# A change to a kernel

A Trainium2 kernel in Tile for eight cores. Each change is traced through the code before it is run; then its result is given, and at the end why.

## The inputs

From the reference program:

~~~python
D_MODEL = 2048
BATCH = 1
SEQ = 512
DEPTH = 1
D_MIX = D_MODEL
CHUNK = 128
SGU_GROUPS = 8
SGU_DIM = (D_MIX // 2) // SGU_GROUPS
SGU_WIDTH = SGU_GROUPS * SGU_DIM
HEAD_DIM = 64
N_Q_HEADS = (D_MIX // 2) // HEAD_DIM
N_KV_HEADS = 2
WINDOW = 128
ATTN_WIDTH = N_Q_HEADS * HEAD_DIM
KV_WIDTH = N_KV_HEADS * HEAD_DIM
IN_WIDTH = 2 * SGU_WIDTH + ATTN_WIDTH + 2 * KV_WIDTH
PEER_HEADS = 8
N_KEYS = 128
N_EXPERTS = N_KEYS * N_KEYS
PEER_TOPK = 16
D_QUERY = 256
EXPERT_BLOCK = 128
EPS = 1e-6
kernel_name = "hybrid_gmlp_swa_sink_peer_block"
_first_inputs = setup_float32
_narrow_inputs = setup_float32
_drawn_inputs = setup_float32
def setup_float32(seed: int = 0) -> dict:
    key = jax.random.key(0)
    ks = jax.random.split(key, 16)
    L = DEPTH
    def nrm(k, shape, scale):
        return jax.random.normal(k, shape, jnp.float32) * scale
    return {
        "x": nrm(ks[0], (BATCH, SEQ, D_MODEL), 1.0),
        "norm1_g": 1.0 + nrm(ks[1], (L, D_MODEL), 0.01),
        "w_in": nrm(ks[2], (L, D_MODEL, IN_WIDTH), D_MODEL ** -0.5),
        "sgu_ln_g": 1.0 + nrm(ks[3], (L, SGU_GROUPS, SGU_DIM), 0.01),
        "sgu_ln_b": nrm(ks[4], (L, SGU_GROUPS, SGU_DIM), 0.01),
        "w_spatial": nrm(ks[5], (L, SGU_GROUPS, CHUNK, CHUNK), CHUNK ** -0.5),
        "b_spatial": 1.0 + nrm(ks[6], (L, SGU_GROUPS, CHUNK), 0.01),
        "attn_sinks": nrm(ks[7], (L, N_Q_HEADS), 0.5),
        "w_out": nrm(ks[8], (L, D_MIX, D_MODEL), D_MIX ** -0.5),
        "norm2_g": 1.0 + nrm(ks[9], (L, D_MODEL), 0.01),
        "w_query": nrm(ks[10], (L, D_MODEL, PEER_HEADS * D_QUERY), D_MODEL ** -0.5),
        "sub_keys": nrm(ks[11], (L, 2, N_KEYS, D_QUERY // 2), (D_QUERY // 2) ** -0.5),
        "expert_down": nrm(ks[12], (L, N_EXPERTS, D_MODEL), D_MODEL ** -0.5),
        "expert_up": nrm(ks[13], (L, N_EXPERTS, D_MODEL), PEER_HEADS ** -0.5),
        "norm_f_g": 1.0 + nrm(ks[14], (D_MODEL,), 0.01),
    }
def setup_float32(seed=0):
    import zlib
    import numpy as np
    out = dict(_first_inputs(seed))
    spreads = {}
    factors = {}
    for name, (base, spread) in spreads.items():
        noise = np.random.default_rng([zlib.crc32(name.encode()), seed]).standard_normal(out[name].shape)
        drawn = base * np.exp(spread * noise) if base else spread * noise
        out[name] = __import__('jax').numpy.asarray(drawn.astype(out[name].dtype))
    for name, factor in factors.items():
        out[name] = (out[name] * factor).astype(out[name].dtype)
    return out
def setup_float32(seed=0):
    out = dict(_narrow_inputs(seed))
    wider = {'norm1_g': 4.32,
     'sgu_ln_g': 7.29,
     'sgu_ln_b': 7.58,
     'b_spatial': 5.83,
     'attn_sinks': 11.51,
     'norm2_g': 3.79,
     'norm_f_g': 6.27}
    for name, times in wider.items():
        mean = out[name].mean()
        out[name] = (mean + times * (out[name] - mean)).astype(out[name].dtype)
    return out
def setup_float32(seed=0):
    import zlib
    import numpy as np
    out = dict(_drawn_inputs(seed))
    spreads = {}
    factors = {}
    for name, (base, spread) in spreads.items():
        noise = np.random.default_rng([zlib.crc32(name.encode()), seed]).standard_normal(out[name].shape)
        drawn = base * np.exp(spread * noise) if base else spread * noise
        out[name] = __import__('jax').numpy.asarray(drawn.astype(out[name].dtype))
    for name, factor in factors.items():
        out[name] = (out[name] * factor).astype(out[name].dtype)
    return out
def setup_inputs():
    return {k: jnp.asarray(v).astype(jnp.bfloat16) for k, v in setup_float32(0).items()}
~~~

## The kernel

This version passes the check below. Parts that the changes do not touch are left out, as marked.

~~~python
from contextlib import ExitStack
import concourse.bass as bass
import concourse.tile as tile
from concourse import mybir
BF = mybir.dt.bfloat16
F32 = mybir.dt.float32
U32 = mybir.dt.uint32
ALU = mybir.AluOpType
ACTF = mybir.ActivationFunctionType
AX = mybir.AxisListType
ALL = ("core_a", "core_b", "hbm")
GROUPS = [list(range(8))]
EPS = 1e-6
NEG = -1e30
MARK = -3e38
def input_shard_spec():
    return {
        "sgu_ln_g": (None, ALL, None),
        "sgu_ln_b": (None, ALL, None),
        "w_spatial": (None, ALL, None, None),
        "b_spatial": (None, ALL, None),
        "attn_sinks": (None, ALL),
        "w_out": (None, None, ALL),
        "norm2_g": (None, ALL),
        "w_query": (None, None, ALL),
        "expert_down": (None, ALL, None),
        "expert_up": (None, ALL, None),
    }
def kernel(tc, ins, outs):
    nc = tc.nc
    out = outs[0]
    x = ins["x"][0]
    w_in = ins["w_in"][0]
    w_out = ins["w_out"][0]
    wq_d = ins["w_query"][0]
    down_d = ins["expert_down"][0]
# ... lines 37 to 39 left out
    with es:
# ... lines 41 to 43 left out
        P = es.enter_context(tc.sbuf_pool(name="persist", bufs=1))
        PS = es.enter_context(tc.psum_pool(name="ps", bufs=1))
        def pg(shape=(128, 512), dt=F32, name="pg"):
            return PS.tile(list(shape), dt, name=name, tag="g", bufs=4)
        def pt(shape=(128, 1024), dt=BF, name="pt"):
            return PS.tile(list(shape), dt, name=name, tag="t", bufs=2)
        def pd(shape=(128, 1024), dt=BF, name="pd"):
            return PS.tile(list(shape), dt, name=name, tag="d", bufs=2)
        ident = P.tile([128, 128], BF, name="ident")
        blk1 = P.tile([128, 128], BF, name="blk1")
        half = P.tile([128, 1], F32, name="half")
        dT = [P.tile([128, 16, 128], BF, name=f"dT{i}") for i in range(16)]
        h2T = [P.tile([128, 8, 512], BF, name=f"h2T{d}") for d in range(2)]
        x2 = P.tile([128, 4, 256], BF, name="x2")
        gf = P.tile([128, 256], BF, name="gf")
        skT = P.tile([128, 2, 128], BF, name="skT")
        qTr = P.tile([128, 2, 512], BF, name="qTr")
        rbc2 = P.tile([128, 512], BF, name="rbc2")
        xt = P.tile([128, 4, 256], BF, name="xt")
        xr = P.tile([128, 2, 512], BF, name="xr")
        p1 = ExitStack()
        A = p1.enter_context(tc.sbuf_pool(name="p1", bufs=1))
        gsm = A.tile([16, 128], BF, name="gsm")
        wsp = A.tile([128, 128], BF, name="wsp")
        g2s = A.tile([2, 128], BF, name="g2s")
        bsp = A.tile([1, 128], BF, name="bsp")
        snk = A.tile([128, 2], BF, name="snk")
        lng = A.tile([128, 2, 128], BF, name="lng")
        sk = A.tile([128, 2, 128], BF, name="sk")
        wo = A.tile([128, 16, 256], BF, name="wo")
        xo = A.tile([128, 4, 256], BF, name="xo")
        wq = A.tile([128, 16, 256], BF, name="wq")
        dns = []
        dn_pool = []
        def load_dn():
            i = len(dns)
            if 3 <= i < 6:
                dn = dn_pool[0].tile([128, 2048], BF, name=f"dnx{i}")
            else:
                dn = P.tile([128, 2048], BF, name="dn", tag="dn", bufs=3)
            nc.sync.dma_start(out=dn[:], in_=down_d[128 * i:128 * (i + 1), :])
            dns.append(dn)
        dpn = [0]
        def dpx(n, engs="a"):
            for _ in range(n):
                if dpn[0] >= 32:
                    return
                i, hf = divmod(dpn[0], 2)
                dpn[0] += 1
                while len(dns) < min(16, i + (6 if i < 3 else 3)):
                    load_dn()
                tp = pd(name="dp")
                for k in range(8):
                    kk = hf * 8 + k
                    nc.tensor.transpose(tp[:, 128 * k:128 * (k + 1)], dns[i][:, 128 * kk:128 * (kk + 1)], ident[:])
                dst = dT[i][:, 8 * hf:8 * hf + 8, :].rearrange("p k e -> p (k e)")
                if engs[dpn[0] % len(engs)] == "a":
                    nc.scalar.copy(dst, tp[:])
                else:
                    nc.vector.tensor_copy(dst, tp[:])
        onef = A.tile([128, 128], F32, name="onef")
        oneb = A.tile([128, 128], BF, name="oneb")
        identf = A.tile([128, 128], F32, name="identf")
        mask = A.tile([128, 2, 256], BF, name="mask")
        kz = [A.tile([128, 512], BF, name=f"kz{h}") for h in range(2)]
        io_p = A.tile([128, 128], mybir.dt.int32, name="io_p")
        io_f = A.tile([128, 128], F32, name="io_f")
        g1T = A.tile([128, 16], F32, name="g1T")
        ss = A.tile([128, 4], F32, name="ss")
        rstd = A.tile([128, 4], F32, name="rstd")
        dg = A.tile([128, 4, 128], F32, name="dg")
        rbc1 = A.tile([128, 512], F32, name="rbc1")
        g2T = A.tile([128, 2], F32, name="g2T")
        wspT = A.tile([128, 128], BF, name="wspT")
        snf = A.tile([128, 2], F32, name="snf")
        vk = A.tile([128, 4, 192], BF, name="vk")
        vg = A.tile([128, 4, 128], BF, name="vg")
        qT = A.tile([128, 512], BF, name="qT")
        ut = A.tile([128, 512], BF, name="ut")
        uT = A.tile([128, 512], BF, name="uT")
        mx = A.tile([128, 2, 2, 2], F32, name="mx")
        nmx = A.tile([128, 2, 2, 2], F32, name="nmx")
        esk = A.tile([128, 2, 2, 2], F32, name="esk")
        den = A.tile([128, 2, 2, 2], F32, name="den")
        bst = A.tile([128, 4, 6], F32, name="bst")
        mv = A.tile([128, 4, 2], F32, name="mv")
        rs = A.tile([128, 4], F32, name="rs")
        vr = A.tile([128, 4], F32, name="vr")
        nmr = A.tile([128, 4], F32, name="nmr")
        vn = A.tile([128, 4, 128], BF, name="vn")
        aT = A.tile([128, 512], BF, name="aT")
        p0 = ExitStack()
        A0 = p0.enter_context(tc.sbuf_pool(name="p0", bufs=1))
        xs = [A0.tile([128, 2048], BF, name="xs", tag="xs", bufs=4) for _ in range(4)]
        CH = ((0, 4), (4, 8), (8, 16))
        wi = [A0.tile([128, b - a, 512], BF, name=f"wi{a}") for a, b in CH]
        junk = A0.tile([128, 2048], BF, name="junk")
        xT = A0.tile([128, 16, 512], BF, name="xT")
        w_v = w_in.rearrange("(k p) c -> p k c", p=128)
        nc.scalar.dma_start(out=gsm[:], in_=ins["norm1_g"][0].rearrange("(k p) -> k p", p=128))
        def load_x(T):
            nc.sync.dma_start(out=xs[T][:], in_=x[128 * T:128 * (T + 1), :])
        load_x(0)
        load_x(1)
        for c in range(3):
            if c == 1:
                load_x(2)
                load_x(3)
            ks = slice(*CH[c])
            for o, n, src in ((128, 128, pid * 128 + 1024), (256, 128, pid * 128 + 2048), (0, 128, pid * 128),
                              (384, 64, (pid // 4) * 64 + 3072), (448, 64, (pid // 4) * 64 + 3200)):
                nc.sync.dma_start(out=wi[c][:, :, o:o + n], in_=w_v[:, ks, bass.ds(src, n)])
        nc.sync.dma_start(out=wo[:], in_=w_out.rearrange("(k p) n -> p k n", p=128))
        nc.sync.dma_start(out=xo[:], in_=x[:, bass.ds(pid * 256, 256)].rearrange("(t p) n -> p t n", p=128))
        for _ in range(3):
            load_dn()
        nc.sync.dma_start(out=wq[:], in_=wq_d.rearrange("(k p) c -> p k c", p=128))
        zero = A.tile([128, 512], BF, name="zero")
        nc.vector.memset(zero[:], 0.0)
        nc.gpsimd.memset(ident[:], 1.0)
        nc.gpsimd.affine_select(out=ident[:], in_=ident[:], compare_op=ALU.is_equal, fill=0.0,
                                base=0, pattern=[[-1, 128]], channel_multiplier=1)
        nc.gpsimd.dma_start(out=wsp[:], in_=ins["w_spatial"][0, 0])
        nc.gpsimd.dma_start(out=g2s[:], in_=ins["norm2_g"][0].rearrange("(k p) -> k p", p=128))
        nc.gpsimd.dma_start(out=bsp[:], in_=ins["b_spatial"][0])
        nc.gpsimd.dma_start(out=snk[:], in_=ins["attn_sinks"][:].to_broadcast([128, 2]))
        nc.gpsimd.dma_start(out=lng[:, 0, :], in_=ins["sgu_ln_g"][0].to_broadcast([128, 128]))
        nc.gpsimd.dma_start(out=lng[:, 1, :], in_=ins["sgu_ln_b"][0].to_broadcast([128, 128]))
        nc.gpsimd.dma_start(out=sk[:], in_=ins["sub_keys"][0].rearrange("s k d -> k s d"))
        nc.gpsimd.memset(onef[:], 1.0)
        nc.gpsimd.memset(half[:], -0.5)
# ... lines 175 to 189 left out
        gfl = ins["norm_f_g"].rearrange("(c n) -> c n", c=8).unsqueeze(1).to_broadcast([8, 16, 256])
        def rsqrt(dst, src, scale):
            nc.gpsimd.tensor_scalar(out=dst, in0=src, scalar1=scale, scalar2=EPS, op0=ALU.mult, op1=ALU.add)
            nc.gpsimd.tensor_tensor(out=dst, in0=dst, in1=half[:, 0:1].to_broadcast([128, dst.shape[-1]]), op=ALU.pow)
        def keep_warm(n, warm=None):
            if warm is None:
                warm = pd((128, 512), F32, name="warm")
            for _ in range(n):
                nc.tensor.matmul(warm[:], zero[:, 0:128], zero[:], start=True, stop=True)
# ... lines 199 to 202 left out
        def xpose(T):
            for hf in range(2):
                tp = pt() if hf == 0 else pd()
                for k in range(8):
                    kk = hf * 8 + k
                    nc.tensor.transpose(tp[:, 128 * k:128 * (k + 1)], xs[T][:, 128 * kk:128 * (kk + 1)], ident[:])
                dst = xT[:, hf * 8:hf * 8 + 8, 128 * T:128 * (T + 1)]
                src = tp[:].rearrange("p (k t) -> p k t", k=8)
                nc.vector.tensor_tensor(out=dst, in0=src, op=ALU.mult,
                                        in1=g1T[:, 8 * hf:8 * hf + 8].unsqueeze(2).to_broadcast([128, 8, 128]))
            nc.scalar.activation(out=junk[:], in_=xs[T][:], func=ACTF.Square, accum_out=ss[:, T:T + 1])
# ... lines 214 to 216 left out
        def proj(c, p):
            cs = slice(256 * p, 256 * p + 256)
            for k in range(4):
                kk = 4 * c + k
                wk_ = wi[min(c, 2)][:, kk - CH[min(c, 2)][0], :]
                wvk = wk_.rearrange("p (m z c) -> p m z c", m=2, z=2)
                f = dict(start=(kk == 0 and p == 0), stop=(kk == 15 and p == 1))
                for b in range(2):
                    T = 2 * p + b
                    nc.tensor.matmul(zn[p][:, b, :], xT[:, kk, 128 * T:128 * (T + 1)], wvk[:, :, 1, :],
                                     start=(kk == 0 and b == 0), stop=(kk == 15 and b == 1))
                nc.tensor.matmul(zq[:, cs], wk_[:, 256:384], xT[:, kk, cs], **f)
                nc.tensor.matmul(zu[:, cs], wk_[:, 0:128], xT[:, kk, cs], **f)
        xpose(0)
        xpose(1)
# ... lines 232 to 235 left out
        proj(1, 0)
        proj(1, 1)
        smq = pt(name="smq")
        nc.tensor.transpose(smq[:, 0:2], g2s[:], ident[0:2, 0:2])
        nc.tensor.transpose(smq[:, 128:256], wsp[:], ident[:])
        nc.tensor.transpose(smq[:, 256:384], sk[:, 0, :], ident[:])
        nc.tensor.transpose(smq[:, 384:512], sk[:, 1, :], ident[:])
        nc.vector.tensor_copy(g2T[:], smq[:, 0:2])
        nc.vector.tensor_copy(wspT[:], smq[:, 128:256])
        nc.vector.tensor_copy(skT[:].rearrange("p a b -> p (a b)"), smq[:, 256:512])
        nc.vector.tensor_scalar(out=snf[:], in0=snk[:], scalar1=8.0, scalar2=None, op0=ALU.mult)
        proj(2, 0)
        proj(2, 1)
        rsqrt(rstd[:], ss[:], 1.0 / 2048)
        nc.vector.tensor_tensor(out=dg[:], in0=identf[:].unsqueeze(1).to_broadcast([128, 4, 128]),
                                in1=rstd[:].unsqueeze(2).to_broadcast([128, 4, 128]), op=ALU.mult)
        rbp = pt((128, 512), F32, name="rbp")
        nc.tensor.matmul(rbp[:], onef[:], dg[:].rearrange("p a b -> p (a b)"), start=True, stop=True)
        nc.scalar.copy(rbc1[:], rbp[:])
        proj(3, 0)
        def kk_evac(T):
            nc.vector.tensor_scalar(out=vk[:, T, 64:192].rearrange("p (r c) -> p r c", r=2),
                                    in0=zn[T // 2][:, T % 2, 128:192].unsqueeze(1).to_broadcast([128, 2, 64]),
                                    scalar1=rstd[:, T:T + 1], scalar2=None, op0=ALU.mult)
        def vv_evac(T):
            nc.vector.tensor_scalar(out=vk[:, T, 0:64], in0=zn[T // 2][:, T % 2, 192:256], scalar1=rstd[:, T:T + 1],
                                    scalar2=None, op0=ALU.mult)
        def vg_evac(T):
            nc.scalar.activation(out=vg[:, T, :], in_=zn[T // 2][:, T % 2, 0:128], func=ACTF.Gelu, scale=rstd[:, T:T + 1])
        def stats(T):
            nc.vector.bn_stats(out=bst[:, T, :], in_=vg[:, T, :])
            nc.vector.bn_aggr(out=mv[:, T, :], in_=bst[:, T, :])
# ... lines 268 to 281 left out
        for T in range(4):
# ... lines 283 to 292 left out
        for T in range(4):
# ... lines 294 to 296 left out
        nc.gpsimd.tensor_tensor(out=vn[:], in0=vn[:], in1=lng[:, 1, :].unsqueeze(1).to_broadcast([128, 4, 128]), op=ALU.add)
        nc.vector.tensor_tensor(out=ut[:], in0=zu[:], in1=rbc1[:], op=ALU.mult)
        nc.scalar.activation(out=uT[:], in_=ut[:], func=ACTF.Gelu)
        vv_evac(2)
        vv_evac(3)
# ... lines 302 to 304 left out
        aTf = A0.tile([128, 8, 512], BF, name="aTf")
        bTf = A0.tile([128, 8, 512], BF, name="bTf")
        sq8 = A0.tile([8, 512], F32, name="sq8")
        C1 = ExitStack()
        cc = C1.enter_context(tc.collective(replica_groups=GROUPS, sems=5,
                                            shared_outs=[aTf[:], bTf[:], sq8[:], h2T[0][:], h2T[1][:]]))
        dn_pool.append(A0)
        for _ in range(3):
            load_dn()
        sk8 = snf[:].unsqueeze(2).to_broadcast([128, 2, 2])
        pb = [A0.tile([128, 2, 2, 256], BF, name=f"pb{p}") for p in range(2)]
        scs = []
        for p in range(2):
            for h in range(2):
                sc = pg((128, 2, 256), name="sc")
                mk = mask[:] if p == 0 else mask[:, 1, :].unsqueeze(1).to_broadcast([128, 2, 256])
                nc.tensor.matmul(sc[:], ident[:], mk, start=True, stop=False)
                for b in range(2):
                    T = 2 * p + b
                    lo = 128 if T == 0 else 0
                    nc.tensor.matmul(sc[:, b, lo:256], qT[:, 128 * T:128 * (T + 1)],
                                     kz[h][:, 128 * T - 128 + lo:128 * T + 128], start=False, stop=(b == 1))
                scs.append(sc)
        for p in range(2):
            for h in range(2):
                nc.vector.tensor_reduce(out=mx[:, p, h, :], in_=scs[2 * p + h][:], axis=AX.X, op=ALU.max)
            nc.vector.tensor_tensor(out=mx[:, p], in0=mx[:, p], in1=sk8, op=ALU.max)
            nc.vector.tensor_scalar(out=nmx[:, p], in0=mx[:, p], scalar1=-0.125, scalar2=None, op0=ALU.mult)
            nc.vector.tensor_tensor(out=esk[:, p], in0=sk8, in1=mx[:, p], op=ALU.subtract)
            for h in range(2):
                for b in range(2):
                    nc.scalar.activation(out=pb[p][:, h, b, :], in_=scs[2 * p + h][:, b, :], func=ACTF.Exp, scale=0.125,
                                         bias=nmx[:, p, h, b:b + 1], accum_out=den[:, p, h, b:b + 1])
            nc.scalar.activation(out=esk[:, p], in_=esk[:, p], func=ACTF.Exp, scale=0.125)
        keep_warm(8)
        bT = A0.tile([128, 512], BF, name="bT")
        def att_den(p):
            nc.vector.tensor_tensor(out=den[:, p], in0=den[:, p], in1=esk[:, p], op=ALU.add)
            nc.vector.reciprocal(den[:, p], den[:, p])
        def scale_probs(p, h, b):
            nc.vector.tensor_scalar(out=pb[p][:, h, b, :], in0=pb[p][:, h, b, :], scalar1=den[:, p, h, b:b + 1],
                                    scalar2=None, op0=ALU.mult)
        def att_norm(p, scale=True):
            tpp = pt((128, 2, 2, 2, 128), name="tpp")
            for h in range(2):
                for b in range(2):
                    if scale:
                        scale_probs(p, h, b)
                    for s in range(2):
                        nc.tensor.transpose(tpp[:, h, b, s, :], pb[p][:, h, b, 128 * s:128 * (s + 1)], ident[:])
            return tpp
        def att_evac(tpp):
            pT = A0.tile([128, 2, 2, 2, 128], BF, name="pT", tag="pT", bufs=2)
            nc.vector.tensor_copy(pT[:, 0], tpp[:, 0])
            nc.scalar.copy(pT[:, 1], tpp[:, 1])
            return pT
        def att_out(p, pT):
            ob = pt((128, 256), F32, name="ob")
            for h in range(2):
                for b in range(2):
                    T = 2 * p + b
                    ss_ = [1] if T == 0 else [0, 1]
                    for s in ss_:
                        nc.tensor.matmul(ob[64 * h:64 * h + 64, 128 * b:128 * (b + 1)], vk[:, T - 1 + s, 0:64],
                                         pT[:, h, b, s, :], start=(s == ss_[0]), stop=(s == 1))
            nc.vector.tensor_copy(bT[:, 256 * p:256 * (p + 1)], ob[:])
# ... lines 371 to 374 left out
        for T in range(4):
            nc.tensor.matmul(sp[:, 128 * T:128 * (T + 1)], vn[:, T, :], wspT[:], start=False, stop=(T == 3))
        pT0 = A0.tile([128, 2, 2, 2, 128], BF, name="pT", tag="pT", bufs=2)
        nc.scalar.copy(pT0[:, 1], tpp0[:, 1])
        att_den(1)
        for h in range(2):
            for b in range(2):
                scale_probs(1, h, b)
        nc.vector.tensor_tensor(out=aT[:], in0=sp[:], in1=uT[:], op=ALU.mult)
        ia = cc.remote_dma_broadcast_einops(aTf[:], aT[:], remote_sem=cc.sems[0], repeat="R p x -> S p R x")
        cc.wait_inc(cc.sems[0], ia, acquire=[aTf[:]])
        nc.vector.tensor_copy(pT0[:, 0], tpp0[:, 0])
        tpp1 = att_norm(1, False)
        att_out(0, pT0)
        pT1 = att_evac(tpp1)
        att_out(1, pT1)
        ib = cc.remote_dma_broadcast_einops(bTf[:], bT[:], remote_sem=cc.sems[1], repeat="R p x -> S p R x")
        cc.wait_inc(cc.sems[1], ib, acquire=[bTf[:]])
        dpx(6, "va")
        h2l = A0.tile([128, 2, 512], BF, name="h2l")
        x2q = A0.tile([128, 2, 512], BF, name="x2q")
        ssr = A0.tile([1, 512], F32, name="ssr")
        xps = [pg(name=f"xp{d}") for d in range(2)]
        for d in range(2):
            ds = slice(128 * d, 128 * (d + 1))
            for k in range(8):
                nc.tensor.matmul(xps[d][:], wo[:, k, ds], aTf[:, k, :], start=(k == 0), stop=False)
            for T in range(4):
                nc.tensor.matmul(xps[d][:, 128 * T:128 * (T + 1)], xo[:, T, ds], ident[:], start=False, stop=False)
        for d in range(2):
            ds = slice(128 * d, 128 * (d + 1))
            for k in range(8):
                nc.tensor.matmul(xps[d][:], wo[:, 8 + k, ds], bTf[:, k, :], start=False, stop=(k == 7))
            nc.vector.tensor_scalar(out=h2l[:, d, :], in0=xps[d][:], scalar1=g2T[:, d:d + 1], scalar2=None, op0=ALU.mult)
            nc.scalar.activation(out=x2q[:, d, :], in_=xps[d][:], func=ACTF.Square)
            ih = cc.remote_dma_broadcast_einops(h2T[d][:], h2l[:, d, :], remote_sem=cc.sems[2 + d],
                                                repeat="R p x -> S p R x")
            cc.wait_inc(cc.sems[2 + d], ih, acquire=[h2T[d][:]])
        for d in range(2):
            nc.scalar.copy(xr[:, d, :], xps[d][:])
        dpx(2, "va")
        ssp = pt((1, 512), F32, name="ssp")
        for d in range(2):
            nc.tensor.matmul(ssp[:], oneb[:, 0:1], x2q[:, d, :], start=(d == 0), stop=(d == 1))
        nc.vector.tensor_copy(ssr[:], ssp[:])
        isq = cc.remote_dma_broadcast_einops(sq8[:], ssr[:], remote_sem=cc.sems[4], repeat="R p x -> S (R p) x")
        cc.wait_inc(cc.sems[4], isq, acquire=[sq8[:]])
        dpx(4, "va")
        qps = [pg(name=f"qp{s}") for s in range(2)]
        def q_half(d, r0=0, r1=8):
            for r in range(r0, r1):
                for s in range(2):
                    nc.tensor.matmul(qps[s][:], wq[:, 2 * r + d, 128 * s:128 * (s + 1)], h2T[d][:, r, :],
                                     start=(d == 0 and r == 0), stop=(d == 1 and r == 7))
        q_half(0)
        r2p = pt((128, 4), F32, name="r2p")
        for T in range(4):
            nc.tensor.matmul(r2p[:, T:T + 1], sq8[:, 128 * T:128 * (T + 1)], onef[0:8, 0:1], start=True, stop=True)
        r2c = A0.tile([128, 4], F32, name="r2c")
        dg2 = A0.tile([128, 4, 128], F32, name="dg2")
        nc.vector.tensor_copy(r2c[:], r2p[:])
        rsqrt(r2c[:], r2c[:], 1.0 / 2048)
        nc.vector.tensor_tensor(out=dg2[:], in0=identf[:].unsqueeze(1).to_broadcast([128, 4, 128]),
                                in1=r2c[:].unsqueeze(2).to_broadcast([128, 4, 128]), op=ALU.mult)
        q_half(1, 0, 5)
        rb2 = pt((128, 512), F32, name="rb2")
        nc.tensor.matmul(rb2[:], onef[:], dg2[:].rearrange("p a b -> p (a b)"), start=True, stop=True)
        nc.scalar.copy(rbc2[:], rb2[:])
        q_half(1, 5, 8)
        for d in range(2):
            for r in range(8):
                nc.vector.tensor_tensor(out=h2T[d][:, r, :], in0=h2T[d][:, r, :], in1=rbc2[:], op=ALU.mult)
        for s in range(2):
            nc.vector.tensor_tensor(out=qTr[:, s, :], in0=qps[s][:], in1=rbc2[:], op=ALU.mult)
        dp0 = pg(name="dpm")
        def down_tile(i, dp):
            for d in range(2):
                if i > 0:
                    dpx(1)
                for r in range(8):
                    nc.tensor.matmul(dp[:], dT[i][:, 2 * r + d, :], h2T[d][:, r, :],
                                     start=(d == 0 and r == 0), stop=(d == 1 and r == 7))
        down_tile(0, dp0)
        for T in range(4):
            xtp = pt((128, 256), name="xtp")
            for d in range(2):
                nc.tensor.transpose(xtp[:, 128 * d:128 * (d + 1)], xr[:, d, 128 * T:128 * (T + 1)], ident[:])
            nc.scalar.copy(xt[:, T, :], xtp[:])
        C1.close()
        order.close()
        es.enter_context(tc.manual_schedule(engines={mybir.EngineType.PE, mybir.EngineType.SP}))
# ... lines 466 to 469 left out
        p0.close()
        p1.close()
        B = es.enter_context(tc.sbuf_pool(name="p2", bufs=1))
        io_j = B.tile([128, 128], F32, name="io_j")
        iota = B.tile([128, 128, 8], BF, name="iota")
        nc.gpsimd.iota(io_j[:], pattern=[[1, 128]], base=0, channel_multiplier=0, allow_small_or_imprecise_dtypes=True)
        nc.gpsimd.tensor_copy(iota[:], io_j[:].unsqueeze(2).to_broadcast([128, 128, 8]))
        io16 = io_j[:, 0:16]
        rcv = [B.tile([16, 8, 48], BF, name=f"rcv{q}") for q in range(4)]
        Gr = [B.tile([128, 8, 16, 16], BF, name=f"Gr{q}") for q in range(4)]
        C2 = ExitStack()
        cc = C2.enter_context(tc.collective(replica_groups=GROUPS, sems=9,
                                            shared_outs=[x2[:]] + [t[:] for t in rcv] + [t[:] for t in Gr]))
        IJWs = []
        def route_p(q):
            rc3 = B.tile([16, 3, 8, 16], BF, name="rc3", tag="rc3", bufs=2)
            nc.vector.tensor_copy(rc3[:], rcv[q][:].rearrange("t r (c k) -> t c r k", c=3))
            ptr = pt((128, 3, 16), name="ptr")
            for c in range(3):
                nc.tensor.transpose(ptr[:, c, :], rc3[:, c].rearrange("t r k -> t (r k)"), ident[0:16, 0:16])
            IJW = B.tile([128, 3, 16], BF, name="IJW", tag="IJW", bufs=4)
            nc.vector.tensor_copy(IJW[:], ptr[:])
            IJWs.append(IJW)
        Gss = {}
        def route_g(q, tb):
            IJW = IJWs[q]
            if tb == 0:
                Gss[q] = B.tile([128, 8, 16, 16], BF, name="Gs", tag="Gs", bufs=2)
            Gs = Gss[q]
            oA = B.tile([128, 128, 8], BF, name="oA", tag="oA", bufs=2)
            oB = B.tile([128, 128, 8], BF, name="oB", tag="oB", bufs=2)
            def bc(c):
                return IJW[:, c, 8 * tb:8 * tb + 8].unsqueeze(1).to_broadcast([128, 128, 8])
# ... lines 503 to 513 left out
            if tb == 0:
                return
            ig = cc.remote_dma_broadcast_einops(Gr[q][:].rearrange("p r i t -> p r (i t)"),
                                                Gs[:].rearrange("p s i t -> p s (i t)"),
                                                remote_sem=cc.sems[4 + q], rearrange="R p S x -> S p R x")
            cc.wait_inc(cc.sems[4 + q], ig, acquire=[Gr[q][:]])
        ix2 = cc.remote_dma_broadcast_einops(x2[:].rearrange("p q n -> p (q n)"), xt[:].rearrange("p q n -> p (q n)"),
                                             remote_sem=cc.sems[8], rearrange="R (S i) x -> S (R i) x", sizes=dict(i=16))
        cc.wait_inc(cc.sems[8], ix2, acquire=[x2[:]])
        ssb = B.tile([128, 4, 256], F32, name="ssb")
        for q in range(4):
            rsp = pt((128, 256), F32, name="rsp")
            for s in range(2):
                nc.tensor.matmul(rsp[:, 128 * s:128 * (s + 1)], qTr[:, s, 128 * q:128 * (q + 1)], skT[:, s, :],
                                 start=True, stop=True)
            nc.scalar.copy(ssb[:, q, :], rsp[:])
        for q in range(4):
            v = B.tile([128, 2, 16], F32, name="v", tag="v", bufs=2)
            ix = B.tile([128, 2, 16], U32, name="ix", tag="ix", bufs=2)
            ixf = B.tile([128, 2, 16], F32, name="ixf", tag="ixf", bufs=2)
            for s in range(2):
                sv = ssb[:, q, 128 * s:128 * (s + 1)]
                wk = B.tile([128, 128], F32, name="wk", tag="wk", bufs=2)
# ... lines 537 to 542 left out
            cd = B.tile([128, 16, 16], F32, name="cd", tag="cd", bufs=2)
            cw = B.tile([128, 256], F32, name="cw", tag="cw", bufs=1)
# ... lines 545 to 547 left out
            tv = B.tile([128, 16], F32, name="tv", tag="tv", bufs=2)
            ti = B.tile([128, 16], U32, name="ti", tag="ti", bufs=2)
# ... lines 550 to 554 left out
            ab = B.tile([128, 2, 16], U32, name="ab", tag="ab", bufs=2)
            abf = B.tile([128, 2, 16], F32, name="abf", tag="abf", bufs=2)
# ... lines 557 to 559 left out
            pk = B.tile([128, 3, 16], BF, name="pk", tag="pk", bufs=2)
            ef = B.tile([128, 2, 16], F32, name="ef", tag="ef", bufs=2)
            for s in range(2):
                oh = B.tile([128, 16, 16], F32, name="oh", tag="oh", bufs=1)
# ... lines 564 to 569 left out
            nm = B.tile([128, 1], F32, name="nm", tag="nm", bufs=2)
            zs = B.tile([128, 1], F32, name="zs", tag="zs", bufs=2)
            nc.vector.tensor_scalar(out=nm[:], in0=tv[:, 0:1], scalar1=-1.0, scalar2=None, op0=ALU.mult)
            nc.scalar.activation(out=tv[:], in_=tv[:], func=ACTF.Exp, bias=nm[:], accum_out=zs[:])
            nc.vector.reciprocal(zs[:], zs[:])
            nc.vector.tensor_scalar(out=pk[:, 2, :], in0=tv[:], scalar1=zs[:], scalar2=None, op0=ALU.mult)
            iq = cc.remote_dma_broadcast_einops(rcv[q][:], pk[:].rearrange("p a b -> p (a b)"), remote_sem=cc.sems[q],
                                                rearrange="R (S i) x -> S i R x", sizes=dict(i=16))
            cc.wait_inc(cc.sems[q], iq, acquire=[rcv[q][:]])
        up = [B.tile([128, 2048], BF, name=f"up{i}") for i in range(8)]
        up = [u[:] for u in up] + [dT[i][:].rearrange("p k e -> p (k e)") for i in range(8)]
        def load_up(i):
            nc.sync.dma_start(out=up[i], in_=up_d[128 * i:128 * (i + 1), :])
        gat = B.tile([128, 4, 16, 128], BF, name="gat")
        for i in range(16):
            if i in (5, 6, 8, 9):
                route_p((5, 6, 8, 9).index(i))
            if 7 <= i < 15:
                route_g((i - 7) // 2, (i - 7) % 2)
            if i > 0:
                dp = pg(name="dpm")
                down_tile(i, dp)
            else:
                dp = dp0
            nc.scalar.activation(out=gat[:, :, i, :], in_=dp[:].rearrange("p (q t) -> p q t", q=4), func=ACTF.Gelu)
            if i >= 4:
                load_up(i - 4)
            if i >= 12:
                load_up(i)
        C2.close()
        for q in range(4):
            for i0, i1 in ((0, 8), (8, 12), (12, 15), (15, 16)) if q == 0 else ((0, 16),):
                gv = gat[:, q, i0:i1].rearrange("p i (r t) -> p i r t", r=8)
                nc.vector.tensor_tensor(out=gv, in0=gv, in1=Gr[q][:, :, i0:i1].rearrange("p r i t -> p i r t"), op=ALU.mult)
        y2 = B.tile([128, 4, 256], BF, name="y2")
        epst = B.tile([128, 1], F32, name="epst")
        nc.gpsimd.memset(epst[:], EPS)
        def gemm_up(q, banks, ns, i0, i1):
            for i in range(i0, i1):
                for n in ns:
                    nc.tensor.matmul(banks[n][:], gat[:, q, i, :], up[i][:, 512 * n:512 * (n + 1)],
                                     start=(i == 0), stop=(i == 15))
        def reduce_out(q, banks, ns):
# ... lines 613 to 621 left out
            with tc.collective(replica_groups=GROUPS, shared_outs=[y2[:]], shared_ins=[ys[:, c0:c1]], sems=1) as cc:
                inc = cc.remote_dma_broadcast_einops(y2[pr, q, :], ys[:, c0:c1], remote_sem=cc.sems[0],
                                                     reduce="R (S i) (c n) -> S (c i) n", op=ALU.add,
                                                     sizes=dict(i=16, c=nch))
                cc.wait_inc(cc.sems[0], inc, acquire=[y2[pr, q, :]], acquire_for_writing=[ys[:, c0:c1]])
        def finish_tile(q, sb):
            fg = dT[12 + q][:].rearrange("p k e -> p (k e)")
            x3 = B.tile([128, 256], F32, name="x3", tag="x3", bufs=2)
            s3 = B.tile([128, 1], F32, name="s3", tag="s3", bufs=2)
            s3b = B.tile([128, 1], BF, name="s3b", tag="s3b", bufs=2)
            jk3 = B.tile([128, 256], BF, name="jk3", tag="jk3", bufs=2)
            fo = B.tile([128, 256], BF, name="fo", tag="fo", bufs=2)
# ... lines 634 to 641 left out
            with tc.collective(replica_groups=GROUPS, shared_outs=[fg], sems=1) as cc:
                inc = cc.remote_dma_broadcast_einops(fg, fo[:], remote_sem=cc.sems[0],
                                                     repeat="R (c i) n -> S (R i) (c n)", sizes=dict(i=16, c=8))
                cc.wait_inc(cc.sems[0], inc, acquire=[fg])
            nc.sync.dma_start(out=out[0, 128 * q:128 * (q + 1), :], in_=fg)
        def banks_for(q):
            return [pg(name="yb") if q % 2 == 0 else (pt if n % 2 == 0 else pd)((128, 512), F32, name="yb2")
                    for n in range(4)]
# ... lines 650 to 667 left out
~~~

## The check

Each version is built for the chip and then run in the instruction-level simulator with its race detector on. The run must end, and the outputs must be finite and agree with the reference within bounds. A version can fail by a data race, a semaphore race, a deadlock, NaN or inf, wrong values, a read of memory that it has not written, or a refusal by the build. The simulator fills memory that was never written with NaN and refuses most reads of bytes that still belong to an earlier tile. Tile gives a tile its slot at its first write; tiles of one tag take their slots in the order in which the code first writes them, while other ready work may be reordered; a deadlock over slots is found when the kernel is built.

## Change 1, to the kernel above

~~~diff
--- before.py
+++ after.py
@@ -13,6 +13,7 @@
 EPS = 1e-6
 NEG = -1e30
 MARK = -3e38
+ON_PE = (0, 1, 5)
 def input_shard_spec():
     return {
         "sgu_ln_g": (None, ALL, None),
@@ -65,7 +66,7 @@
         A = p1.enter_context(tc.sbuf_pool(name="p1", bufs=1))
         gsm = A.tile([16, 128], BF, name="gsm")
         wsp = A.tile([128, 128], BF, name="wsp")
-        g2s = A.tile([2, 128], BF, name="g2s")
+        g2s = A.tile([1, 256], BF, name="g2s")
         bsp = A.tile([1, 128], BF, name="bsp")
         snk = A.tile([128, 2], BF, name="snk")
         lng = A.tile([128, 2, 128], BF, name="lng")
@@ -81,26 +82,30 @@
                 dn = dn_pool[0].tile([128, 2048], BF, name=f"dnx{i}")
             else:
                 dn = P.tile([128, 2048], BF, name="dn", tag="dn", bufs=3)
-            nc.sync.dma_start(out=dn[:], in_=down_d[128 * i:128 * (i + 1), :])
+            src = down_d[128 * i:128 * (i + 1), :]
+            if i in ON_PE:
+                nc.sync.dma_start(out=dn[:], in_=src)
+            else:
+                nc.sync.dma_start(out=dn[:].rearrange("(g a) (e c) -> g a e c", g=4, e=4),
+                                  in_=src.rearrange("(e a) (g c) -> g a e c", e=4, g=4))
             dns.append(dn)
-        dpn = [0]
-        def dpx(n, engs="a"):
-            for _ in range(n):
-                if dpn[0] >= 32:
-                    return
-                i, hf = divmod(dpn[0], 2)
-                dpn[0] += 1
-                while len(dns) < min(16, i + (6 if i < 3 else 3)):
-                    load_dn()
-                tp = pd(name="dp")
-                for k in range(8):
-                    kk = hf * 8 + k
-                    nc.tensor.transpose(tp[:, 128 * k:128 * (k + 1)], dns[i][:, 128 * kk:128 * (kk + 1)], ident[:])
-                dst = dT[i][:, 8 * hf:8 * hf + 8, :].rearrange("p k e -> p (k e)")
-                if engs[dpn[0] % len(engs)] == "a":
-                    nc.scalar.copy(dst, tp[:])
-                else:
-                    nc.vector.tensor_copy(dst, tp[:])
+        def dp_pe(i, hf):
+            tp = pd(name="dp")
+            v = dns[i][:].rearrange("e (p k) -> e k p", k=16)
+            for k in range(8):
+                nc.tensor.transpose(tp[:, 128 * k:128 * (k + 1)], v[:, 8 * hf + k], ident[:])
+            return i, hf, tp
+        def dp_ev(st, eng="a"):
+            i, hf, tp = st
+            dst = dT[i][:, 8 * hf:8 * hf + 8, :].rearrange("p k e -> p (k e)")
+            if eng == "a":
+                nc.scalar.copy(dst, tp[:])
+            else:
+                nc.vector.tensor_copy(dst, tp[:])
+        def dpv(i, hf):
+            v = dns[i][:].rearrange("p (e b k) -> p k e b", e=4, k=16)
+            nc.vector.transpose(dT[i][:, 8 * hf:8 * hf + 8, :].rearrange("p k (e a) -> p k e a", e=4),
+                                v[:, 8 * hf:8 * hf + 8])
         onef = A.tile([128, 128], F32, name="onef")
         oneb = A.tile([128, 128], BF, name="oneb")
         identf = A.tile([128, 128], F32, name="identf")
@@ -157,14 +162,14 @@
         nc.sync.dma_start(out=xo[:], in_=x[:, bass.ds(pid * 256, 256)].rearrange("(t p) n -> p t n", p=128))
         for _ in range(3):
             load_dn()
-        nc.sync.dma_start(out=wq[:], in_=wq_d.rearrange("(k p) c -> p k c", p=128))
+        nc.sync.dma_start(out=wq[:], in_=wq_d.rearrange("(p k) c -> p k c", k=16))
         zero = A.tile([128, 512], BF, name="zero")
         nc.vector.memset(zero[:], 0.0)
         nc.gpsimd.memset(ident[:], 1.0)
         nc.gpsimd.affine_select(out=ident[:], in_=ident[:], compare_op=ALU.is_equal, fill=0.0,
                                 base=0, pattern=[[-1, 128]], channel_multiplier=1)
         nc.gpsimd.dma_start(out=wsp[:], in_=ins["w_spatial"][0, 0])
-        nc.gpsimd.dma_start(out=g2s[:], in_=ins["norm2_g"][0].rearrange("(k p) -> k p", p=128))
+        nc.gpsimd.dma_start(out=g2s[:], in_=ins["norm2_g"][:])
         nc.gpsimd.dma_start(out=bsp[:], in_=ins["b_spatial"][0])
         nc.gpsimd.dma_start(out=snk[:], in_=ins["attn_sinks"][:].to_broadcast([128, 2]))
         nc.gpsimd.dma_start(out=lng[:, 0, :], in_=ins["sgu_ln_g"][0].to_broadcast([128, 128]))
@@ -236,11 +241,12 @@
         proj(1, 0)
         proj(1, 1)
         smq = pt(name="smq")
-        nc.tensor.transpose(smq[:, 0:2], g2s[:], ident[0:2, 0:2])
+        for d in range(2):
+            nc.tensor.transpose(smq[:, 2 * d:2 * d + 1], g2s[:].rearrange("o (p d) -> o d p", d=2)[:, d], ident[0:1, 0:1])
         nc.tensor.transpose(smq[:, 128:256], wsp[:], ident[:])
         nc.tensor.transpose(smq[:, 256:384], sk[:, 0, :], ident[:])
         nc.tensor.transpose(smq[:, 384:512], sk[:, 1, :], ident[:])
-        nc.vector.tensor_copy(g2T[:], smq[:, 0:2])
+        nc.vector.tensor_copy(g2T[:], smq[:, 0:4:2])
         nc.vector.tensor_copy(wspT[:], smq[:, 128:256])
         nc.vector.tensor_copy(skT[:].rearrange("p a b -> p (a b)"), smq[:, 256:512])
         nc.vector.tensor_scalar(out=snf[:], in0=snk[:], scalar1=8.0, scalar2=None, op0=ALU.mult)
@@ -309,7 +315,7 @@
         cc = C1.enter_context(tc.collective(replica_groups=GROUPS, sems=5,
                                             shared_outs=[aTf[:], bTf[:], sq8[:], h2T[0][:], h2T[1][:]]))
         dn_pool.append(A0)
-        for _ in range(3):
+        for _ in range(4):
             load_dn()
         sk8 = snf[:].unsqueeze(2).to_broadcast([128, 2, 2])
         pb = [A0.tile([128, 2, 2, 256], BF, name=f"pb{p}") for p in range(2)]
@@ -336,7 +342,8 @@
                     nc.scalar.activation(out=pb[p][:, h, b, :], in_=scs[2 * p + h][:, b, :], func=ACTF.Exp, scale=0.125,
                                          bias=nmx[:, p, h, b:b + 1], accum_out=den[:, p, h, b:b + 1])
             nc.scalar.activation(out=esk[:, p], in_=esk[:, p], func=ACTF.Exp, scale=0.125)
-        keep_warm(8)
+        keep_warm(4)
+        d0 = [dp_pe(0, 0), dp_pe(0, 1)]
         bT = A0.tile([128, 512], BF, name="bT")
         def att_den(p):
             nc.vector.tensor_tensor(out=den[:, p], in0=den[:, p], in1=esk[:, p], op=ALU.add)
@@ -387,39 +394,59 @@
         tpp1 = att_norm(1, False)
         att_out(0, pT0)
         pT1 = att_evac(tpp1)
+        dp_ev(d0[0])
+        dp_ev(d0[1])
         att_out(1, pT1)
         ib = cc.remote_dma_broadcast_einops(bTf[:], bT[:], remote_sem=cc.sems[1], repeat="R p x -> S p R x")
         cc.wait_inc(cc.sems[1], ib, acquire=[bTf[:]])
-        dpx(6, "va")
+        d1 = [dp_pe(1, 0), dp_pe(1, 1)]
+        load_dn()
+        dp_ev(d1[0])
+        dp_ev(d1[1])
+        for i in (2, 3, 4):
+            dpv(i, 0)
+            dpv(i, 1)
+        load_dn()
         h2l = A0.tile([128, 2, 512], BF, name="h2l")
         x2q = A0.tile([128, 2, 512], BF, name="x2q")
         ssr = A0.tile([1, 512], F32, name="ssr")
         xps = [pg(name=f"xp{d}") for d in range(2)]
         for d in range(2):
-            ds = slice(128 * d, 128 * (d + 1))
+            ds = slice(d, 256, 2)
             for k in range(8):
                 nc.tensor.matmul(xps[d][:], wo[:, k, ds], aTf[:, k, :], start=(k == 0), stop=False)
             for T in range(4):
                 nc.tensor.matmul(xps[d][:, 128 * T:128 * (T + 1)], xo[:, T, ds], ident[:], start=False, stop=False)
         for d in range(2):
-            ds = slice(128 * d, 128 * (d + 1))
+            ds = slice(d, 256, 2)
             for k in range(8):
                 nc.tensor.matmul(xps[d][:], wo[:, 8 + k, ds], bTf[:, k, :], start=False, stop=(k == 7))
             nc.vector.tensor_scalar(out=h2l[:, d, :], in0=xps[d][:], scalar1=g2T[:, d:d + 1], scalar2=None, op0=ALU.mult)
             nc.scalar.activation(out=x2q[:, d, :], in_=xps[d][:], func=ACTF.Square)
-            ih = cc.remote_dma_broadcast_einops(h2T[d][:], h2l[:, d, :], remote_sem=cc.sems[2 + d],
-                                                repeat="R p x -> S p R x")
+            ih = cc.remote_dma_broadcast_einops(h2T[d][:].rearrange("p c x -> p (c x)"), h2l[:, d, :],
+                                                remote_sem=cc.sems[2 + d], repeat="R (i c) x -> S (R i) (c x)",
+                                                sizes=dict(i=16, c=8))
             cc.wait_inc(cc.sems[2 + d], ih, acquire=[h2T[d][:]])
         for d in range(2):
             nc.scalar.copy(xr[:, d, :], xps[d][:])
-        dpx(2, "va")
         ssp = pt((1, 512), F32, name="ssp")
         for d in range(2):
             nc.tensor.matmul(ssp[:], oneb[:, 0:1], x2q[:, d, :], start=(d == 0), stop=(d == 1))
         nc.vector.tensor_copy(ssr[:], ssp[:])
         isq = cc.remote_dma_broadcast_einops(sq8[:], ssr[:], remote_sem=cc.sems[4], repeat="R p x -> S (R p) x")
         cc.wait_inc(cc.sems[4], isq, acquire=[sq8[:]])
-        dpx(4, "va")
+        d5 = [dp_pe(5, 0), dp_pe(5, 1)]
+        dp_ev(d5[0])
+        dp_ev(d5[1])
+        for T in range(4):
+            xtp = pt((128, 256), name="xtp")
+            for d in range(2):
+                nc.tensor.transpose(xtp[:, 128 * d:128 * (d + 1)], xr[:, d, 128 * T:128 * (T + 1)], ident[:])
+            nc.scalar.copy(xt[:, T, :].rearrange("p (m d) -> p d m", d=2), xtp[:].rearrange("p (d m) -> p d m", d=2))
+        for i in (6, 7):
+            dpv(i, 0)
+            dpv(i, 1)
+            load_dn()
         qps = [pg(name=f"qp{s}") for s in range(2)]
         def q_half(d, r0=0, r1=8):
             for r in range(r0, r1):
@@ -427,6 +454,7 @@
                     nc.tensor.matmul(qps[s][:], wq[:, 2 * r + d, 128 * s:128 * (s + 1)], h2T[d][:, r, :],
                                      start=(d == 0 and r == 0), stop=(d == 1 and r == 7))
         q_half(0)
+        q_half(1, 0, 2)
         r2p = pt((128, 4), F32, name="r2p")
         for T in range(4):
             nc.tensor.matmul(r2p[:, T:T + 1], sq8[:, 128 * T:128 * (T + 1)], onef[0:8, 0:1], start=True, stop=True)
@@ -436,30 +464,22 @@
         rsqrt(r2c[:], r2c[:], 1.0 / 2048)
         nc.vector.tensor_tensor(out=dg2[:], in0=identf[:].unsqueeze(1).to_broadcast([128, 4, 128]),
                                 in1=r2c[:].unsqueeze(2).to_broadcast([128, 4, 128]), op=ALU.mult)
-        q_half(1, 0, 5)
+        q_half(1, 2, 8)
         rb2 = pt((128, 512), F32, name="rb2")
         nc.tensor.matmul(rb2[:], onef[:], dg2[:].rearrange("p a b -> p (a b)"), start=True, stop=True)
         nc.scalar.copy(rbc2[:], rb2[:])
-        q_half(1, 5, 8)
-        for d in range(2):
-            for r in range(8):
-                nc.vector.tensor_tensor(out=h2T[d][:, r, :], in0=h2T[d][:, r, :], in1=rbc2[:], op=ALU.mult)
         for s in range(2):
             nc.vector.tensor_tensor(out=qTr[:, s, :], in0=qps[s][:], in1=rbc2[:], op=ALU.mult)
         dp0 = pg(name="dpm")
         def down_tile(i, dp):
             for d in range(2):
-                if i > 0:
-                    dpx(1)
                 for r in range(8):
                     nc.tensor.matmul(dp[:], dT[i][:, 2 * r + d, :], h2T[d][:, r, :],
                                      start=(d == 0 and r == 0), stop=(d == 1 and r == 7))
         down_tile(0, dp0)
-        for T in range(4):
-            xtp = pt((128, 256), name="xtp")
-            for d in range(2):
-                nc.tensor.transpose(xtp[:, 128 * d:128 * (d + 1)], xr[:, d, 128 * T:128 * (T + 1)], ident[:])
-            nc.scalar.copy(xt[:, T, :], xtp[:])
+        for d in range(2):
+            for r in range(8):
+                nc.vector.tensor_tensor(out=h2T[d][:, r, :], in0=h2T[d][:, r, :], in1=rbc2[:], op=ALU.mult)
         C1.close()
         order.close()
         es.enter_context(tc.manual_schedule(engines={mybir.EngineType.PE, mybir.EngineType.SP}))
@@ -470,6 +490,10 @@
         p0.close()
         p1.close()
         B = es.enter_context(tc.sbuf_pool(name="p2", bufs=1))
+        gat = B.tile([128, 4, 16, 128], BF, name="gat")
+        u0 = B.tile([128, 512], F32, name="u0")
+        nc.vector.tensor_tensor(out=u0[:], in0=dp0[:], in1=rbc2[:], op=ALU.mult)
+        nc.scalar.activation(out=gat[:, :, 0, :], in_=u0[:].rearrange("p (q t) -> p q t", q=4), func=ACTF.Gelu)
         io_j = B.tile([128, 128], F32, name="io_j")
         iota = B.tile([128, 128, 8], BF, name="iota")
         nc.gpsimd.iota(io_j[:], pattern=[[1, 128]], base=0, channel_multiplier=0, allow_small_or_imprecise_dtypes=True)
@@ -527,7 +551,14 @@
                 nc.tensor.matmul(rsp[:, 128 * s:128 * (s + 1)], qTr[:, s, 128 * q:128 * (q + 1)], skT[:, s, :],
                                  start=True, stop=True)
             nc.scalar.copy(ssb[:, q, :], rsp[:])
+        def expand(i):
+            while len(dns) <= i:
+                load_dn()
+            dpv(i, 0)
+            dpv(i, 1)
         for q in range(4):
+            if q in (2, 3):
+                expand(6 + q)
             v = B.tile([128, 2, 16], F32, name="v", tag="v", bufs=2)
             ix = B.tile([128, 2, 16], U32, name="ix", tag="ix", bufs=2)
             ixf = B.tile([128, 2, 16], F32, name="ixf", tag="ixf", bufs=2)
@@ -580,7 +611,6 @@
         up = [u[:] for u in up] + [dT[i][:].rearrange("p k e -> p (k e)") for i in range(8)]
         def load_up(i):
             nc.sync.dma_start(out=up[i], in_=up_d[128 * i:128 * (i + 1), :])
-        gat = B.tile([128, 4, 16, 128], BF, name="gat")
         for i in range(16):
             if i in (5, 6, 8, 9):
                 route_p((5, 6, 8, 9).index(i))
@@ -589,9 +619,9 @@
             if i > 0:
                 dp = pg(name="dpm")
                 down_tile(i, dp)
-            else:
-                dp = dp0
-            nc.scalar.activation(out=gat[:, :, i, :], in_=dp[:].rearrange("p (q t) -> p q t", q=4), func=ACTF.Gelu)
+                nc.scalar.activation(out=gat[:, :, i, :], in_=dp[:].rearrange("p (q t) -> p q t", q=4), func=ACTF.Gelu)
+            if 4 <= i < 10:
+                expand(i + 6)
             if i >= 4:
                 load_up(i - 4)
             if i >= 12:
~~~

### Trace

1. The diff in order.
 - `ON_PE = (0, 1, 5)`; `g2s` becomes [1, 256].
 - `load_dn`: for blocks outside `ON_PE` a blocked DMA into `dn` (tag "dn", 3 slots, or `dnx3..5`).
 - `dpx` splits into `dp_pe` (PSUM tag "d"), `dp_ev` and `dpv` (VectorE 32×32 transpose).
 - `wq` and `g2s` DMAs use a new order; `smq` takes two one-column transposes; `g2T` reads columns 0 and 2.
 - Four early loads replace three; `keep_warm(4)`; `d0` is held in both "d" slots; then `d1`, `dpv` 2 to 4, two loads.
 - `ds = slice(d, 256, 2)`; the `h2T` broadcast pattern changes; `d5`; `xtp` moves up; `dpv` 6 and 7.
 - `q_half` is split differently; `h2T` scaling moves behind `down_tile(0)`; `u0` and `gat` are new at the start of `B`; `expand` makes blocks 8 to 15.

2. Which model index does each operand carry? On core R, `xps[d]` row m is column 256R + 2m + d. The broadcast `R (i c) x -> S (R i) (c x)` sends m = 8i + c to partition 16R + i, slot c. With p = 16R + i, the index is 16p + 2c + d. `wq` loaded as `(p k) c` holds index 16p + k, used at k = 2r + d. These agree. For m = 127, d = 1, R = 7: i = 15, c = 7, p = 127, k = 15, index 2047.

3. `dp_pe`: `e (p k) -> e k p` transposes to dT[p, k, e] = down[e, 16p + k], agreeing with step 2. The half hf = 1 writes k 8 to 15.

4. `dpv`: the load gives dn[32g + a, 512e + c] = down[32e + a, 512g + c]. With c = 16b + k, the block transpose swaps a and b inside quadrant g, so dT[32g + b, k, 32e + a] = down[32e + a, 16(32g + b) + k], the same layout. Three free dims and a bf16 SBUF operand on each side fit VectorE, whose transpose the Trainium skill's VectorE page describes as a grid of independent 32×32 blocks. That is exactly the form used.

5. Does the SBUF side of that load mis-address? `dn[:].rearrange("(g a) (e c) -> g a e c", g=4, e=4)` has g stepping 32 rows and a stepping one. The Trainium skill's DMA page warns that a later dim stepping partitions is mis-addressed. Here g and a are adjacent in order, so together they are a single step of one row with count 128, and e and c likewise merge to 2048 contiguous elements. The destination stream is the plain tile in its own order; only the DRAM side is permuted. It is correct when reduced to that form; whether the builder always reduces it is not printed. This stays a residual risk.

6. Slots of "dn". Blocks 0, 1, 2 fill three slots; 3, 4, 5 go to `A0`. Block 6 is now traced before `dp_pe(0, *)`, the last readers of block 0. Is that a cycle? As data and slots those PE transposes need only block 0, `ident` and the "d" slots, none of which waits for block 6; the next SP load (7) is traced after `d1`. Even with SP in order there is no cycle. Then 7 takes 1's slot, 8 takes 2's after `dpv(2)`, 9 takes 6's, 10 takes 7's. `expand(11)` loads into 8's slot after `expand(8)`; 15 uses 12's after `expand(12)` at i = 6. All readers precede.

7. PSUM tag "d": `d0` occupies both slots until two `dp_ev` copies, traced after `att_evac(tpp1)`. Printed allocations between are "t" tiles (`tpp`, `ob`). The allocation of `sp` is in left-out lines. The copies themselves need only the `d0` transposes as data. `d1` and `d5` follow matching evacuations. No printed line closes a cycle.

8. `smq`: the PSUM page says that a 2-byte transpose with an odd count zeroes the next half-word. Outputs at columns 0 and 2 zero columns 1 and 3, which nothing reads; `smq[:, 0:4:2]` reads 0 and 2. Both starts are 4-byte aligned. g2T[m, d] = norm2_g[2m + d], matching `ds`.

9. Scaling. `down_tile(0)` reads unscaled `h2T`; `u0 = dp0 * rbc2` restores the per-token factor before Gelu. `h2T` is multiplied afterwards and Tile orders the write behind the matmul reads; tiles 1 to 15 see scaled data. `u0` takes one PSUM input and one SBUF input, legal on VectorE. `q_half` uses unscaled `h2T` and `qTr` multiplies by `rbc2`, as before. The split 0 to 2 and 2 to 8 covers every r, stop at r = 7.

10. `xt`: xtp[t, 128d + m] is column 2m + d; the copy writes through `p (m d) -> p d m`, giving natural order. `xr` is copied before `d5`, so it is written. "t" tiles ssp, four xtp, r2p, rb2 each have an evacuation that follows.

11. Late phase. `expand(8)` and `expand(9)` precede the down loop; `expand(i + 6)` for i = 4 to 9 makes 10 to 15, before `down_tile(10)` at i = 10. `load_up(8)` at i = 12 overwrites `dT[0]`; `load_up(12)` overwrites `dT[4]`, and `load_up(15)` `dT[7]`: all read earlier. `expand(15)` at i = 9 writes `dT[15]`, untouched by `load_up`. SP order places load 11 before `load_up(1)`, with its slot freed by VectorE work that awaits no later SP load.

12. Space: `u0` adds 2048 bytes. Summing printed tiles, P is 104,964 bytes and B was 106,848, 211,812 together; `u0` makes 213,860 against about 212,800. Does it overflow? The same sum for phase one gives P + A + A0 = 104,964 + 39,332 + 101,392 = 245,688, already above about 212,800 in the version that passes. So the sum of tiles is not the peak: space is reused within a pool by lifetime. `u0` dies after one Gelu, before `up` and `y2` fill. The earlier `gat` was live at the later peak anyway. An exact peak cannot be formed, so a small risk of H remains.

13. Weighing: layouts agree, slots release in order and the zeroed columns are unread. The riskiest access is the blocked load into `dn`; it closes because `(g a)` and `(e c)` keep the tile's own order. Next are the space margin and the slots that `d0` holds across left-out lines. The forecast is that the version passes.

Verdict before the run: it passes the check (chance of passing: 77 in 100).

### Result

The version was refused by the build.

~~~text
ValueError: Not enough space for pool "p2" with 106.59375 kb per partition, max_allocated=0 in MemoryType.SB. There was 105.3125 kb per partition left
Pool allocated at kernel.py:564
~~~

## Trying a fix

The message charges pool "p2", which is `B`, with 106.59375 kb per partition, against the 105.3125 kb left. The excess is 1.28125 kb, or 1312 bytes. Step 12 formed a sum and then relied on reuse by lifetime, but in this pool each untagged tile has a name of its own and adds its own bytes. The line `u0 = B.tile([128, 512], F32, name="u0")` adds 512 × 4 = 2048 bytes, exactly 2 kb; `gat` only moved. Without `u0` the pool needs 104.59375 kb and fits by 0.71875 kb. A bfloat16 `u0` would give back only 1 kb and still not fit. One repair is to give the scaled product a place outside new SBUF. `dp0` is already a float32 PSUM tile of the same shape, and VectorE may write PSUM in a 4-byte dtype, so the product can stay there.

~~~diff
--- before.py
+++ after.py
@@ -492,7 +492,6 @@
         B = es.enter_context(tc.sbuf_pool(name="p2", bufs=1))
         gat = B.tile([128, 4, 16, 128], BF, name="gat")
-        u0 = B.tile([128, 512], F32, name="u0")
-        nc.vector.tensor_tensor(out=u0[:], in0=dp0[:], in1=rbc2[:], op=ALU.mult)
-        nc.scalar.activation(out=gat[:, :, 0, :], in_=u0[:].rearrange("p (q t) -> p q t", q=4), func=ACTF.Gelu)
+        nc.vector.tensor_tensor(out=dp0[:], in0=dp0[:], in1=rbc2[:], op=ALU.mult)
+        nc.scalar.activation(out=gat[:, :, 0, :], in_=dp0[:].rearrange("p (q t) -> p q t", q=4), func=ACTF.Gelu)
         io_j = B.tile([128, 128], F32, name="io_j")
         iota = B.tile([128, 128, 8], BF, name="iota")
~~~

Pool "p2" falls to 104.59375 kb and fits. The multiply reads and writes each float32 element at the same address, after the last matmul of `down_tile(0, dp0)`, and Gelu waits for it. `dp0` keeps its "g" slot until Gelu, as it did before the change, with three other slots. The main remaining risks were hidden by the refusal: both "d" slots held by `d0` across left-out lines, and the blocked load into `dn`. Chance of passing: 78 in 100.

The patched version was refused by the build.

~~~text
ValueError: Unable to balance aps with more than 3 dims for APs dn_215 and expert_down with shapes [4, 128, 1, 512] and [4, 32, 4, 512]; aps [[65536, 4], [512, 128], [1, 1], [1, 512]] and [[512, 4], [2048, 32], [65536, 4], [1, 512]]
Generated at kernel.py:89
ant_traceback:   File "test.py", line 543, in test_kernel
_ret = kernel(tc, ins, outs)
File "kernel.py", line 164, in kernel
load_dn()
File "kernel.py", line 89, in load_dn
nc.sync.dma_start(out=dn[:].rearrange("(g a) (e c) -> g a e c", g=4, e=4),
I-216:  SP DMACopy wait:S[DMAHW0_88]>=48 out=[sym_ap(dn_215)] in=[sym_ap(expert_down)] queue=qSPDynamicHW mode=Copy oob_is_err=True cce_op=AluOpType.bypass single_packet=False ant_dge_precooked=False  update:S[DMAHW0_88]+=16 layer=timed_kernel
~~~

### A second try, on top of the first

The first fault is gone: "p2" is no longer refused, and a fault that it hid now shows. The message is about the blocked `dma_start` in `load_dn`. A DMA copy cannot be balanced over more than three dims, and the two sides get [4, 128, 1, 512] and [4, 32, 4, 512]. On the `expert_down` side g, a, e and c step 512, 2048, 65536 and 1, so none merge. Step 5 reduced only the `dn` side; the permuted side keeps four dims. The repair must take one dim out of the copy. With g outside, one copy fills rows 32g to 32g + 31 from columns 512g to 512g + 511, in dims a, e, c. Taking g also keeps the `dn` rows as one leading dim, as the `wo` load does. No other printed local DMA has four dims.

~~~diff
--- before.py
+++ after.py
@@ -87,6 +87,7 @@
                 nc.sync.dma_start(out=dn[:], in_=src)
             else:
-                nc.sync.dma_start(out=dn[:].rearrange("(g a) (e c) -> g a e c", g=4, e=4),
-                                  in_=src.rearrange("(e a) (g c) -> g a e c", e=4, g=4))
+                for g in range(4):
+                    nc.sync.dma_start(out=dn[32 * g:32 * (g + 1), :].rearrange("a (e c) -> a e c", e=4),
+                                      in_=src[:, 512 * g:512 * (g + 1)].rearrange("(e a) c -> a e c", e=4))
             dns.append(dn)
         def dp_pe(i, hf):
~~~

Each copy now has steps 2048, 65536 and 1 with counts 32, 4 and 512 on the `expert_down` side, the same three-dim form as the `wo` load. The four copies cover every row and column of `dn` once, so `dpv` reads the same layout. Each blocked load costs four SP copies instead of one, all waiting on the same slot. Remaining risks are the VectorE transpose patterns and the "d" slots across left-out lines. Chance of passing: 77 in 100.

The patched version passed the check.

The pass bears out both causes and confirms the patched copies; the patched version was not run on a chip. The patch cures both faults and keeps the change, giving up the earlier release of the "g" slot and one copy per blocked load. "all waiting on the same slot" is false for block 2, which takes the third slot of tag "dn" while that slot is still unused, and for blocks 3 and 4, whose `dnx` tiles are outside that tag.

## Why change 1 failed

By the message, a pool must fit in what is left. The printed tiles of `B`, each tag times its `bufs` and padded to 32 bytes as in the Tile notes, give exactly the size charged. Before the change no `u0` existed and 736 bytes stayed free. The second rule, from the second message, is that both sides of a copy must balance within three dims; the old `load_dn` copied rows in their own order.

On a chip. The build refuses this version, so no program exists and nothing reaches a chip.

The trace in hindsight. Steps 12 and 5 are the wrong ones. Step 12 formed 213,860 against about 212,800 and withdrew with "space is reused within a pool by lifetime". That rule came from the phase-one sum of 245,688 and had no printed support; lines left out before `aTf` likely change what phase one holds at once. "`u0` dies after one Gelu, before `up` and `y2` fill" was therefore no closure. Padding was also missed: `B` is 109,152 bytes and the printed `P` tiles come to 104,992, leaving about 107,800.

Step 5 asked only whether the blocked load mis-addresses. It noted that "only the DRAM side is permuted" but did not count that side's dims, and took the load as correct once the `dn` side was reduced.

Step 13 rested on both: it ranked the space margin below the blocked load, and closed that load because `(g a)` and `(e c)` keep the tile's own order.

To carry over. When a change adds a tile with a tag of its own to an SBUF pool, add up every tag times its `bufs`, padded to 32 bytes, and compare with what the other open pools leave. Do not dismiss an overflow by assuming lifetime reuse because a different pool's sum also looks too large. For a rearranged DMA, count the dims that stay unmerged on each side: one side that reduces to a plain tile does not reduce the other.
